# A change to a kernel

A Trainium2 kernel in raw Bass. Each change is traced through the code before it is run; then its result is given, and at the end why.

## The inputs

From the reference program:

~~~python
D_MODEL = 1024
BATCH = 1
SEQ = 256
DEPTH = 2
N_MIXERS = 2
ROPE_THETA = 500000.0
ROT_DIM = 16
Q_BLOCK = 128
NORM_EPS = 1e-6
NEG_INF = -1e30
DA_HEAD_DIM = 64
DA_V_DIM = 2 * DA_HEAD_DIM
DA_HEADS = D_MODEL // DA_V_DIM
NSA_HEAD_DIM = 64
NSA_HEADS = D_MODEL // NSA_HEAD_DIM
NSA_KV_GROUPS = 2
NSA_HEADS_PER_GROUP = NSA_HEADS // NSA_KV_GROUPS
NSA_CMP_BLOCK = 32
NSA_CMP_STRIDE = 16
NSA_CMP_HIDDEN = 4 * NSA_HEAD_DIM
NSA_SEL_BLOCK = 64
NSA_TOP_N = 16
NSA_WINDOW = 512
NSA_FORCE = 1e4
NSA_IN_DIM = NSA_HEADS * NSA_HEAD_DIM + 6 * NSA_KV_GROUPS * NSA_HEAD_DIM + 3 * NSA_HEADS
MOE_GROUPS = 4
MOE_EXPERTS_PER_GROUP = 8
MOE_EXPERTS = MOE_GROUPS * MOE_EXPERTS_PER_GROUP
MOE_TOP_K = 2
MOE_HIDDEN = D_MODEL // 4
GRID_W = 64
ROPE_THETA_2 = 10000.0
EPS = 1e-6
PLE_DIM = 256
MLA_HEADS = 8
MLA_Q_LORA = 256
MLA_KV_LORA = 128
MLA_NOPE = 64
MLA_ROPE = 32
MLA_V = 64
GLA_HEADS = 4
GLA_DK = 64
GLA_DV = 128
GLA_GATE_RANK = 16
GLA_GATE_NORM = 16.0
GLA_CHUNK = 64
def setup_inputs(seed=0):
    out = dict(first_inputs(seed))
    for name, value in second_inputs(seed + 1).items():
        if name != "x":
            out[name + "_2"] = value
    return out
def setup_inputs(seed=0):
    import zlib
    import numpy as np
    out = dict(_drawn_inputs(seed))
    spreads = {}
    factors = {'diff_lambda': 6.576,
     'diff_subln_g': 3.99,
     'nsa_cmp_pos': 8.0,
     'nsa_cmp_b1': 8.0,
     'moe_b_group': 8.0,
     'moe_b_expert': 6.658,
     'mla_q_norm_2': 8.0,
     'mla_kv_norm_2': 8.0,
     'gla_gate_w_fwd_2': 4.258,
     'gla_gate_b_fwd_2': 8.0,
     'gla_gate_w_bwd_2': 4.289,
     'gla_gate_b_bwd_2': 8.0,
     'gla_norm_2': 8.0,
     'gqa_q_norm_2': 8.0,
     'gqa_k_norm_2': 8.0,
     'ple_gate_b_2': 8.0}
    for name, (base, spread) in spreads.items():
        noise = np.random.default_rng([zlib.crc32(name.encode()), seed]).standard_normal(out[name].shape)
        drawn = base * np.exp(spread * noise) if base else spread * noise
        out[name] = __import__('jax').numpy.asarray(drawn.astype(out[name].dtype))
    for name, factor in factors.items():
        out[name] = (out[name] * factor).astype(out[name].dtype)
    return out
~~~

## The kernel

This version passes the check below. Parts that the changes do not touch are left out, as marked.

~~~python
import itertools
import math
from contextlib import ExitStack
import numpy as np
import concourse.bass as bass
from concourse import mybir
F32 = mybir.dt.float32
BF16 = mybir.dt.bfloat16
I32 = mybir.dt.int32
U32 = mybir.dt.uint32
ALU = mybir.AluOpType
ACT = mybir.ActivationFunctionType
AX = mybir.AxisListType.X
P = 128
T = 256
TT = T // P
# ... lines 17 to 28 left out
E1, TOPK, E1_FF = 32, 2, 256
BLK = 32
E1_BLOCKS = (TOPK * T + E1 * (BLK - 1)) // BLK + 1
E1_GROUPS = E1_BLOCKS // 4
E1_FIXED = (0, 8, 16, 24)
E1_LATER = E1_GROUPS - 1
E1_PLACES = 4 * E1_LATER
# ... lines 36 to 38 left out
PACKED = TOPK * T
assert E1_BLOCKS % 4 == 0 and RING == 12 and E1_FIXED[0] == 0 and PACKED == 4 * P
CONST = {}
def _layout():
    at = 0
    for name, n in (("ident", P), ("ones", P), ("mean", P), ("before", P), ("inv_freq", 1),
                    ("ones64", P), ("rot64", P), ("iota", P), ("slots", P), ("tri_f", P), ("tri_b", P),
                    ("slot_col", E1_GROUPS), ("spill", E1), ("first", E1), ("bump", E1), ("limits", T // BLK), ("step", 1),
                    ("chunk", 4), ("fold", 2 * NCMP), ("cmp_ok", TT * NCMP), ("cmp_bd", 2),
                    ("cos_m", T), ("sin_m", T), ("cos_g", T), ("sin_g", T),
                    ("eighth", 48), ("mod8", C)):
        CONST[name] = (at, n)
        at += n
    return at
# ... lines 53 to 62 left out
def shape_constants():
    c = np.zeros((P, N_CONST), np.float32)
    def put(name, a):
        at, n = CONST[name]
        c[:a.shape[0], at:at + n] = a
    def rotation(size, base, half, parts):
        r = np.zeros((P, P), np.float32)
        for b in range(base, parts, size):
            for i in range(half):
                r[b + half + i, b + i] = -1.0
                r[b + i, b + half + i] = 1.0
# ... lines 74 to 85 left out
    lane = BLK * E1_LATER * (i // BLK) + i % BLK
    fixed = BLK * (E1_AWAY + i // BLK) + i % BLK
    put("slots", np.broadcast_to(fixed.astype(np.float32), (P, P)))
    g = np.arange(E1_GROUPS)
    put("slot_col", np.where(g[None, :] == 0, fixed[:, None], lane[:, None] + BLK * (g[None, :] - 1)).astype(np.float32))
    own = np.array([E1_FIXED.index(e) if e in E1_FIXED else -1 for e in range(E1)])
    put("bump", np.broadcast_to(np.where(own < 0, BLK, 0).astype(np.float32), (P, E1)))
    put("first", np.broadcast_to(np.where(own < 0, -BLK, BLK * (E1_AWAY + own)).astype(np.float32), (P, E1)))
    put("spill", np.broadcast_to(np.where(own < 0, 0, -BLK - BLK * (E1_AWAY + own)).astype(np.float32), (P, E1)))
    limits = np.broadcast_to((BLK * np.arange(T // BLK)).astype(np.float32), (E1, T // BLK)).copy()
    limits[list(E1_FIXED), 0] = 2 * T
    put("limits", limits)
    put("chunk", np.broadcast_to((P * np.arange(4)).astype(np.float32), (P, 4)))
    second = np.append(np.where(own < 0, 0, BLK), 0).astype(np.float32)
# ... lines 100 to 125 left out
def program(nc, A, out):
    ctx = ExitStack()
    with ctx:
        sems = {}
        def S(name):
            if name not in sems:
                sems[name] = ctx.enter_context(nc.semaphore(name))
            return sems[name]
        def sb(name, shape, dt=F32):
            return ctx.enter_context(nc.sbuf_tensor(name, shape, dt))
        ps = ctx.enter_context(nc.psum_tensor("ps", [P, 8, 512], F32))
        ring = sb("ring", [P, RING, SLOT])
        cst = sb("cst", [P, N_CST])
        xT = sb("xT", [P, C, T])
        hT = sb("hT", [P, C, T])
        qT = sb("qT", [P, C, T])
        kT = sb("kT", [P, C, T])
        both = sb("both", [P, 2 * 2048 + BLK])
        vt = both[:, 0:2048]
        yT = both[:, 2048:4096].rearrange("p (c t) -> p c t", c=C)
        oT = sb("oT", [P, C, T])
        sqb = sb("sqb", [P, 1024])
        pb = sb("pb", [P, 2, 512])
        ptb = sb("ptb", [P, 2, 512])
        cosd = sb("cosd", [P, 2, T])
        identb = sb("identb", [P, P], BF16)
        trib = sb("trib", [P, P], BF16)
        colsA = sb("colsA", [P, 3, P])
        rows1b = sb("rows1", [P, 1100])
        rows1 = rows1b[0:1, :]
        wrb = sb("wr", [P, 2 * C * 52])
        gwb = sb("gw", [P, 2, T])
        extra = sb("extra", [P, 1536])
        cpad = extra[:, 1280:1536].rearrange("p (k n) -> p k n", k=C)
        mod = sb("mod", [P, 2, 48])
        modA = sb("modA", [P, 5, C])
        st = sb("st", [P, T])
        pn = sb("pn", [P, 512])
        rtmp = sb("rtmp", [P, 512])
        mx = sb("mx", [P, 2, 16])
        coef = sb("coef", [P, 8])
# ... lines 167 to 172 stand in the diff
        Dg, DAg = Dp[:, :, 0:P], Dp[:, :, P:2 * P]
        Cgb = pn[:, :].rearrange("p (b t) -> p b t", b=2)
        Cg = Cgb[:, 0, :]
        Lp = sb("Lp", [P, 2, TT, 4])
        i8 = sb("i8", [P, 2, TT, 8], U32)
        misc = sb("misc", [P, 64])
# ... lines 179 to 183 left out
        def K(name, parts=P):
            at, n = CONST[name]
            return cst[0:parts, at:at + n]
# ... lines 187 to 189 left out
        h_tokk = oT[:, :, :].rearrange("p c t -> p (c t)").rearrange("p (a k q) -> p a k q", a=TT, k=C)
        packed = both[:, 0:4096].rearrange("p (k s) -> p k s", k=C)
        packed_from = bass.AP(packed.tensor, packed.offset, [list(packed.ap[0]), [PACKED, C], [1, PACKED + BLK]])
        xblk = [hT[:, 4 * b:4 * b + 4, :].rearrange("p c t -> p (c t)").rearrange("p (k s) -> p k s", k=C) for b in range(2)]
# ... lines 194 to 204 left out
        const4 = CONST["slots"][0], CONST["slots"][0] + 512
        assert const4[1] + 512 <= CONST["cos_g"][0]
        guests = [[tiles(yT, 0, 4), tiles(yT, 4, 4)],
                  [tiles(cosd, 0, 2), wrb[:, 0:512], rows1b[:, 0:1024]],
                  [tiles(gwb, 0, 2), rtmp[:, :]] + [cst[:, at:at + 512] for at in const4],
# ... lines 210 to 223 left out
        posi = yT[:, 2, :].bitcast(I32)
# ... lines 225 to 238 left out
        R1, at = {}, 0
        for name, n in (("c", 8), ("final_g", 8), ("ln1_g_2", 16), ("ln1_b_2", 16), ("ln2_g_2", 16),
# ... lines 241 to 243 left out
            R1[name] = (at, n)
            at += n
# ... lines 246 to 278 left out
        def copy_to(*pairs, func=ACT.Copy):
# ... lines 280 to 317 left out
        def twice(dst):
            return [(lambda b, g=g: ps[64 * g:64 * g + 64, b, 0:T], dst[64 * half:64 * half + 64, g, :])
                    for g in range(2) for half in range(2)]
# ... lines 321 to 416 left out
        for tt in range(TT):
# ... lines 418 to 429 left out
        def ple_gate_jobs(layer, pairs):
            for s in pairs:
                def ev(bank, s=s):
                    for a in range(2):
                        c0 = T * (2 * s + a)
                        last = nc.scalar.activation(vt[:, c0:c0 + T], ps[:, bank, T * a:T * a + T], ACT.Sigmoid,
                                                    bias=col("ple_gate_b_2", 8 * layer + 2 * s + a))
# ... lines 437 to 515 left out
        def gathered_gain(m, k):
            if m < 2:
                return turned1[:, 0, k:k + 1], turned1[:, 1, k:k + 1]
            return turned2[:, 0, m - 2, k:k + 1], turned2[:, 1, m - 2, k:k + 1]
# ... lines 520 to 568 left out
        def pn_columns(i, c, tt):
            first = next(b for b in pn_batch if i in b)[0] if i < 8 else 8
            at = 0
            for x in range(first, i):
                at += pns[x][0][0].shape[-1] // T * TT * pns[x][1].shape[-1]
            w = pns[i][1].shape[-1]
            return slice(at + (TT * c + tt) * w, at + (TT * c + tt + 1) * w)
# ... lines 576 to 585 left out
        def step(kind, pairs, rows, first=True, last=True, out=None, scale=64 ** -0.5, coef=None, cmp=None):
            steps.append(dict(kind=kind, pairs=pairs, rows=rows, first=first, last=last, out=out, scale=scale,
# ... lines 588 to 597 left out
        for c in range(4):
            step("mla", [(qT[0:96, h, :], kT[0:96, h, :], [vm[:, tt, h, :] for tt in range(TT)])
                         for h in (2 * c, 2 * c + 1)], half_rows, out=oT[:, c, :], scale=96 ** -0.5)
# ... lines 601 to 612 left out
        for k, xs in st_span.items():
            for i, x in enumerate(xs):
# ... lines 615 to 620 left out
                if x["last"] and (at := i) in ADA_STEP.get(k, ()):
                    a = ADA_X[k] + ADA_STEP[k].index(at)
# ... lines 623 to 640 left out
        def stat(x, what):
            a = ("max", "bias", "sum", "coef").index(what)
            return mx[:, x["n"] % 2, 4 * a:4 * a + 4]
        at = [flat(qT)[:, 1024 * d:1024 * d + 1024].rearrange("p (a n) -> p a n", a=8) for d in range(2)]
# ... lines 645 to 658 left out
        rt_lg = rtv(0, 72, a=TT)
        rt_g8, rt_m8, rt_oh4 = rtv(72, 16, a=TT), rtv(88, 16, a=TT), rtv(104, 8, a=TT)
        rt_le, rt_L = rtv(112, 64, a=TT), rtv(304, 64, a=TT)
        rt_oh = rt[:, 176:304].rearrange("p (b a n) -> p b a n", b=2, a=TT)
        rt_c, rt_e, rt_t8 = rtv(432, 20), rtv(452, 8), rtv(460, 8, 32)
        rt_t8b = rtv(1072, 16)
# ... lines 665 to 670 stand in the diff
        rt_new, rt_count = rtv(700, E1_PLACES, 1), rtv(750, E1_PLACES, 1)
# ... lines 672 to 679 stand in the diff
        def _(sp):
            for tt in range(TT):
                sp.dma_start(sq[:, 1024 * tt:1024 * tt + 1024], A["x"][0, P * tt:P * tt + P, :]).then_inc(S("x_in"), 16)
            def load(n, dst, src, wait=True):
                if n >= RING:
# ... lines 685 to 724 left out
            def load_experts1(m):
# ... lines 726 to 728 left out
                def fixed(s):
# ... lines 730 to 732 left out
                def block_at(g, j):
                    q = E1_LATER * j + g - 1
                    return (sp.value_load(ids[0:1, 0, q:q + 1], min_val=0, max_val=E1 - 1),
                            sp.value_load(ids[0:1, 1, q:q + 1], min_val=0, max_val=1))
# ... lines 737 to 740 left out
                for s in range(12):
                    fixed(s)
                sp.wait_ge(S("ids_ready"), m + 1)
                for g in range(1, E1_GROUPS):
                    at = [block_at(g, j) for j in range(4)]
                    for s in range(12):
                        routed(g, s, *at[s % 4])
            def load_experts2(l):
# ... lines 749 to 760 left out
                def load_guests(gs):
                    for g in gs:
                        at = 0
                        for piece in guests[g]:
                            n = piece.shape[-1]
                            sp.dma_start(piece, rows(0, GUESTS[g])[:, at:at + n]).then_inc(S(f"guest{guest_batch(g)}"), 16)
                            at += n
                        assert at == SLOT
# ... lines 769 to 794 left out
                for half in range(2):
                    for s in range(44, 48):
                        n, cols = e2_slot[l, E2_GROUPS - 1, s], slice(1024 * half, 1024 * half + 1024)
                        if half == 0:
                            sp.wait_ge(S("slot_used"), n - RING + 1)
                        sp.dma_start(ring[:, n % RING, cols], rows(E2_GROUPS - 1, s)[:, cols])\
                            .then_inc(S(f"slot{n % RING}" if half else "first_halves"), 16)
# ... lines 802 to 828 left out
        def _(pe):
# ... lines 830 to 869 left out
            def pn_sums(b):
                for i in pn_batch[b]:
# ... lines 872 to 874 left out
                    for c in range(n // T):
                        for tt in range(TT):
                            for a in range(len(srcs)):
                                at = n * a + T * c + P * tt
# ... lines 879 to 881 left out
            def pn_spread(i):
# ... lines 883 to 886 left out
                for c in range(n // T):
                    for tt in range(TT):
                        for h in range(w):
                            at, m = pn_columns(i, c, tt).start + h, P // w
# ... lines 891 to 943 left out
            def router_rows(m, bank, c0):
# ... lines 945 to 947 left out
                if m < 2:
                    mmul(ps[:, bank, c0:c0 + 36], K("ones", 1), rows1[0:1, RB0 + 36 * m:RB0 + 36 * m + 36],
                         start=False, stop=True)
                    for k in range(C):
                        r, at = 32 * (k // 2), 16 - 16 * (k % 2)
# ... lines 953 to 1106 left out
            def turn_heads(s):
# ... lines 1108 to 1110 left out
                for h, tt in itertools.product(range(2), range(TT)):
                    at = P * (2 * s + h)
                    last = tr(ps[:, 6 + s % 2, T * h + P * tt:T * h + P * tt + P], h_tok[:, tt, at:at + P])
# ... lines 1114 to 1119 left out
            def route1(m):
                ada_part(ADA_FIRST + ADA_ROUTER[m], ps[:, 0, 0:T])
                idle_products(1, 4)
                sel = rt_sel(E1)
# ... lines 1124 to 1127 left out
                rank_of(sel, E1, m).then_inc(S("rank_mm"), 1)
# ... lines 1129 to 1153 left out
            def gather():
                for k in range(C):
                    for tt in range(TT):
                        last = mmul(ps[:, 4 + k // 4, P * (k % 4):P * (k % 4) + P], h_tokk[:, tt, k, :],
                                    Dg[:, tt, :], start=(tt == 0), stop=(tt == 1))
                    if k % 4 == 3:
                        last.then_inc(S("xg_mm"), 1)
            def experts1(m):
                n0, ff, g0, x0 = slot_moe[m], E1_FF, E1_GROUPS * m, E1_HALVES * m
# ... lines 1163 to 1174 stand in the diff
                            last = mmul(ps[:, bank + k % 4 // 2, T * (k % 2):T * (k % 2) + T], h_tokk[:, tt, k, :],
# ... lines 1176 to 1192 stand in the diff
                                if k == C - 1:
                                    last.then_inc(S("slot_used"), 1)
                def scatter(g):
                    pe.wait_ge(S("e1_C"), g0 + g + 1)
                    for h in range(2):
# ... lines 1198 to 1209 left out
                def down(g):
                    pe.wait_ge(S("e1_hidT"), g0 + g + 1)
                    w = [slot_of(g, 8 + j) for j in range(4)]
                    for c in range(2):
                        for h in range(2):
                            for j in range(4):
                                last = mmul(ps[32 * j:32 * j + 32, 6 + h, :], hidT[:, c, 32 * j:32 * j + 32],
                                            w[j][:, D * c + 512 * h:D * c + 512 * h + 512],
                                            start=(c == 0), stop=(c == 1))
                                if c == 1 and h == 1:
# ... lines 1220 to 1227 stand in the diff
                        pe.wait_ge(S("Lw_ready"), m + 1)
                        for a in range(4):
                            for tt in range(TT):
                                o0 = T * (a % 2) + P * tt
# ... lines 1232 to 1249 stand in the diff
                l = m - 2
                def slot_of(i, s):
                    if i == 0 and s in GUESTS:
                        g = GUESTS.index(s)
                        gs = guest_batches[guest_batch(g)]
                        pe.wait_ge(S(f"guest{guest_batch(g)}"), 16 * sum(len(guests[x]) for x in gs) * (l + 1))
# ... lines 1256 to 1263 left out
                def spread_deviations():
                    for tt in range(TT):
                        for a, x in enumerate((rstd, away)):
                            last = mmul(ps[:, 7, T * a + P * tt:T * a + P * tt + P],
                                        x[:, tt:tt + 1].to_broadcast([P, P]), ident, start=True, stop=True)
# ... lines 1269 to 1287 left out
                def last_rows():
                    for which, name in enumerate(("ln2_g_2", "ln2_b_2")):
                        if which:
                            pe.wait_ge(S("tail_rows"), 1)
                        for c in range(C):
                            last = mmul(ps[:, 4 + c // 4, P * (c % 4):P * (c % 4) + P],
                                        col(name, C + c).to_broadcast([P, P]), ident, start=True, stop=True)
# ... lines 1295 to 1404 left out
            def gla_updates():
                await_need(pe, ("job", ev_gv[1]))
                pe.wait_ge(S("at_ready"), 2)
                for d in range(2):
                    for h in range(4):
                        c, half = h // 2, h % 2
# ... lines 1411 to 1553 left out
        def _(act):
            func = nc.scalar.activation
            chain = [0]
            def link(ins):
                chain[0] += 1
                ins.then_inc(S("act_chain"), 1)
                act.wait_ge(S("act_chain"), chain[0])
            def ada_row(x, bank):
                act.wait_ge(S("slot_used"), ada_slot(ADA_FIRST + x, 3) + 1)
                func(ada_rows[x], ps[:, bank, 0:T], ACT.Copy).then_inc(S("ada_evac"), 1)
# ... lines 1564 to 1573 left out
            def std(n):
                act.wait_ge(S("sq_mm"), plain(n) + 1)
                w = 64 if n else T
                func(st[:, 0:w], ps[:, 2, 0:w], ACT.Sqrt, bias=eps_col, scale=1.0 / D).then_inc(S("std_ready"), 1)
            def gain(n):
# ... lines 1579 to 1581 left out
                for c in range(GAIN_ACT):
                    if c % 2 == 0:
                        act.wait_ge(S("xn_ready"), 4 * scaled(n) + c // 2 + 1)
                    by, add = gain_of(n, c)
                    if add is None:
                        last = func(dst[:, c, :], dst[:, c, :], ACT.Copy, scale=by)
                    else:
                        last = func(dst[:, c, :], dst[:, c, :], ACT.Identity, scale=by, bias=add)
# ... lines 1590 to 1603 left out
            def pn_roots(b):
                act.wait_ge(S("pn_mm"), pn_batch[b][-1] + 1)
                for size in sorted({pns[i][2] for i in pn_batch[b]}):
# ... lines 1607 to 1609 left out
                    last = func(pn[:, cols], ps[:, 7, cols], ACT.Sqrt, bias=eps_col, scale=1.0 / size)
# ... lines 1611 to 1618 left out
            def exps(x):
# ... lines 1620 to 1623 left out
                for tt, cols in enumerate([slice(0, P), slice(P, P + T)] if x["causal"] else
                                          [slice(0, T), slice(T, 2 * T)]):
                    for u in range(2):
                        a = 2 * tt + u
                        last = func(p[:, u, cols], ps[:, b + u, cols], ACT.Exp, bias=stat(x, "bias")[:, a:a + 1],
                                    scale=x["scale"], accum_out=stat(x, "sum")[:, a:a + 1])
                last.then_inc(S("exp_done"), 1)
            def attention(name):
                xs = st_span[name]
                ada = ADA_STEP.get(name, ())
                def move(x):
# ... lines 1635 to 1638 left out
                    if x["kind"] == "diff":
                        last = func(pt[:, 0, 0:384], ps[:, 6 + n % 2, 0:384], ACT.Copy)
                    elif x["causal"]:
                        last = func(pt[:, :, 0:384], ps[:, 6:8, 0:384], ACT.Copy)
                    else:
                        last = func(pt, ps[:, 6:8, :], ACT.Copy)
# ... lines 1645 to 1649 left out
                for i, x in enumerate(xs):
                    if name == "nsa" or i >= 2:
                        exps(x)
                    if name == "nsa" and i == 0:
                        act.wait_ge(S("sc_sub"), 1)
                        for tt in range(TT):
                            last = func(PC[:, tt, :, 0:NCMP], PC[:, tt, :, 0:NCMP], ACT.Exp, scale=0.125)
# ... lines 1657 to 1659 left out
                    if name == "nsa" and i == 2:
                        act.wait_ge(S("pct_mm"), 1)
                        func(PcT.rearrange("p g t -> p (g t)"), ps[:, o_user["pc"] % 2, :], ACT.Copy)\
# ... lines 1663 to 1670 left out
                if name == "diff":
# ... lines 1672 to 1674 left out
                    func(pn[:, 0:16], pn[:, 0:16], ACT.Sqrt, bias=eps_col, scale=1.0 / P).then_inc(S("pn_std"), 1)
# ... lines 1676 to 1678 left out
            def tokens(m, tt):
# ... lines 1680 to 1682 left out
                rows = h_tokk[:, tt].rearrange("p k q -> p q k"), psf(tok_bank(tt), 2).rearrange("p (q k) -> p q k", k=C)
                if m < 2:
                    last = func(*rows, ACT.Copy, scale=rstd[:, tt:tt + 1])
                else:
                    last = func(*rows, ACT.Identity, scale=rstd[:, tt:tt + 1], bias=away[:, tt:tt + 1])
                if tt == 1:
                    last.then_inc(S("tok_ready"), 1)
            def root(m):
                func(misc[:, 54:55], eps_col, ACT.Sqrt)
                act.wait_ge(S("max_ready"), 2 * m + 1)
                func(rstd, mean_var[:, :, 1], ACT.Sqrt, bias=eps_col).then_inc(S("sum_ready"), 1)
                func(misc[:, 57:58], eps_col, ACT.Exp)
            def route1(m):
                root(m)
                act.wait_ge(S("max_ready"), 2 * m + 2)
                for tt in range(TT):
                    last = func(rt_e[:, 4 * tt:4 * tt + 4], rt_lg[:, tt, 0:4], ACT.Exp, bias=rt_c[:, tt:tt + 1],
# ... lines 1700 to 1706 left out
            def route2(m):
                root(m)
                act.wait_ge(S("max_ready"), 2 * m + 2)
                for tt in range(TT):
                    last = func(affL[:, 0, tt, 0:E2], rt_lg[:, tt, 0:E2], ACT.Exp, bias=rt_c[:, tt:tt + 1],
                                accum_out=rt_c[:, 2 + tt:3 + tt])
                last.then_inc(S("sum_ready"), 1)
                tokens(m, 0)
# ... lines 1715 to 1729 stand in the diff
                        last = func(packed[:, k, T * p:T * p + T], ps[:, bank + c // 2, T * (c % 2):T * (c % 2) + T],
                                    ACT.Identity, scale=by, bias=add)
                    last.then_inc(S("e1_xg_ready"), 1)
                def blocks(g):
                    for j in range(4):
                        q = E1_LATER * j + g - 1
# ... lines 1736 to 1752 stand in the diff
                    act.wait_ge(S("slot_used"), n0 + 12 * g + 12)
                    for h in range(2):
                        func(Yg[:, 512 * h:512 * h + 512], ps[:, 6 + h, :], ACT.Copy).then_inc(S(f"e1_Y{h}"), 1)
            def experts2(m):
                l = m - 2
                def gathered(n):
                    for h in range(2):
                        act.wait_ge(S("xg_mm"), 2 * n - 1 + h)
                        for c in range(4):
                            by, add = gathered_gain(m, 4 * h + c)
                            last = func(xg[:, 4 * h + c, :], ps[:, 4 + h, P * c:P * c + P], ACT.Identity,
                                        scale=by, bias=add)
                        last.then_inc(S("xg_ready"), 1)
                gathered(E2_GROUPS * l + 1)
                for i in range(E2_GROUPS):
                    n = E2_GROUPS * l + i + 1
                    act.wait_ge(S("C_mm"), n)
                    func(Cg[:, :], ps[:, 6, 0:T], ACT.Copy).then_inc(S("C_ready"), 1)
                    if i == 1:
                        act.wait_ge(S("p_mm"), l + 1)
                        func(tiles(hT, 2, 2), ps[:, 7, :], ACT.Copy).then_inc(S("pT_ready"), 1)
# ... lines 1774 to 1780 left out
                    if i + 1 < E2_GROUPS:
                        gathered(n + 1)
                    if final(l, i):
                        for which in range(2):
                            act.wait_ge(S("tail_mm"), which + 1)
                            func(tail_rows[which], psf(4, 2), ACT.Copy).then_inc(S("tail_rows"), 1)
                    act.wait_ge(S("slot_used"), e2_slot[l, i, 47] + 1)
                    for h in range(2):
                        func(Yg2[:, 512 * h:512 * h + 512], ps[:, 6 + h, :], ACT.Copy).then_inc(S(f"Y_ready{h}"), 1)
            def gla_gates():
# ... lines 1791 to 1793 left out
                func(lnb[0], lnb[0], ACT.Exp, scale=-1.0)
                link(func(lnb[1], lnb[1], ACT.Exp, scale=-1.0))
                for d in range(2):
                    func(lnb[d], lnb[d], ACT.Ln, bias=1.0).then_inc(S("ln_ready"), 1)
            def gla_decays():
                for d in range(2):
                    act.wait_ge(S("cum_mm"), d + 1)
                    func(gE[d][0], ps[:, 6 + d, :], ACT.Exp, scale=1.0 / 16.0)
                    func(gE[d][1], ps[:, 6 + d, :], ACT.Exp, scale=-1.0 / 16.0).then_inc(S("e_ready"), 1)
                for d in range(2):
                    act.wait_ge(S("diff_ready"), d + 1)
                    func(gE[d][2], gE[d][2], ACT.Exp, scale=1.0 / 16.0).then_inc(S("el_ready"), 1)
# ... lines 1806 to 1821 left out
            for name in ("gqa_q_norm_2", "gqa_k_norm_2"):
                a, _ = R1[name]
                for half in range(2):
                    param(rowsA[a:a + 1, 1, 64 * half:64 * half + 64], A[name])
            param(rowsA[0:32, 2, :], A["nsa_cmp_pos"].rearrange("l a (j e) d -> (l a j) (e d)", e=2))
            act.dma_start(posi, A["positions"].to_broadcast([P, T])).then_inc(S("others"), 16)
# ... lines 1828 to 1831 left out
            for a in range(4):
                func(pair_dst(xT, a), ps[:, a, :], ACT.Copy).then_inc(S("x_turned"), 1)
            squares(0)
            act.wait_ge(S("cols_mm"), 1)
            func(colsA[:, :, :].rearrange("p a n -> p (a n)"), ps[:, 4, 0:384], ACT.Copy).then_inc(S("cols_ready"), 1)
# ... lines 1837 to 1843 left out
            func(ada_rows01, ps[:, 0, :], ACT.Copy).then_inc(S("ada_evac"), 1)
# ... lines 1845 to 1854 left out
            for s in range(4):
                act.wait_ge(S("pn_mm"), s + 1)
                func(pair_dst(qT, s), ps[:, 6 + s % 2, :], ACT.Copy, scale=coef[:, 2:3]).then_inc(S("pn_sq"), 1)
# ... lines 1858 to 1863 left out
            for m in range(2):
                func(gh[:, m, :], ps[:, 6, 32 * m:32 * m + 30], ACT.Gelu_apprx_tanh, bias=col("nsa_cmp_b1", m))
            for m in range(2):
                for g in range(2):
                    src = ps[:, 6, 64 + 32 * m + NCMP * g:64 + 32 * m + NCMP * g + NCMP]
                    last = func(gh8[:, m, g, :, 0:NCMP],
                                src.rearrange("p (o n) -> p o n", o=1).to_broadcast([P, 8, NCMP]),
                                ACT.Gelu_apprx_tanh, bias=col("nsa_cmp_b1", 2 + m))
# ... lines 1872 to 1874 left out
            func(vt[:, 0:512], ps[:, 7, :], ACT.Copy).then_inc(S("vt_ready"), 1)
            act.wait_ge(S("vt_mm"), 2)
            func(sc_rows.rearrange("p g t -> p (g t)"), ps[:, 6, :], ACT.Copy).then_inc(S("vt_ready"), 1)
# ... lines 1878 to 1921 left out
            func(rstd, mean_var[:, :, 1], ACT.Sqrt, bias=eps_col).then_inc(S("std_ready"), 1)
        @block.vector
        def _(dve):
            V = nc.vector
            chain = [0]
            def link(ins):
                chain[0] += 1
                ins.then_inc(S("dve_chain"), 1)
                dve.wait_ge(S("dve_chain"), chain[0])
# ... lines 1931 to 1939 left out
            def scale(n):
# ... lines 1941 to 1943 left out
                if n:
                    V.reciprocal(st[:, 0:64], st[:, 0:64]).then_inc(S("spread_in"), 1)
                    dve.wait_ge(S("spread_mm"), 1 + plain(n))
                    by = ps[:, 3, 0:T]
                else:
                    link(V.reciprocal(st[:, :], st[:, :]))
                    by = st[:, :]
# ... lines 1951 to 1991 left out
            def router_weights(m, bank=4, c0=128):
# ... lines 1993 to 1996 left out
                by = modA[:, 2 * m + 1, :] if m < 2 else colsA[:, 1, R1["ln1_g_2"][0] + 8 * (m - 2):][:, 0:C]
# ... lines 1998 to 2004 left out
            def gain(n):
                dst = hT if n < 4 else xT
                dve.wait_ge(S("xn_ready"), 4 * scaled(n) + 4)
                for c in range(GAIN_ACT, C):
                    by, add = gain_of(n, c)
# ... lines 2010 to 2061 left out
            def neg_max(x):
                n, b, m = x["n"], 2 + 2 * (x["n"] % 2), stat(x, "max")
                dve.wait_ge(S("s_done"), n + 1)
                if x["causal"]:
                    V.tensor_reduce(m[:, 0:2], ps[:, b:b + 2, 0:P], AX, ALU.max)
                    link(V.tensor_reduce(m[:, 2:4], ps[:, b:b + 2, P:P + T], AX, ALU.max))
                else:
                    link(V.tensor_reduce(m.rearrange("p (t u) -> p u t", t=TT),
                                         ps[:, b:b + 2, :].rearrange("p u (t n) -> p u t n", t=TT), AX, ALU.max))
                V.tensor_scalar(stat(x, "bias"), m, -x["scale"], None, ALU.mult).then_inc(S("nm_ready"), 1)
            def normalise(x):
# ... lines 2073 to 2083 left out
                else:
# ... lines 2085 to 2087 left out
                    for tt, cols in enumerate((slice(0, P), slice(P, P + T)) if x["causal"] else
                                              (slice(0, T), slice(T, 2 * T))):
                        w = cols.stop - cols.start
                        rb = r[:, 2 * tt:2 * tt + 2].rearrange("p (u o) -> p u o", o=1).to_broadcast([P, 2, w])
# ... lines 2092 to 2138 left out
            def route1(m):
                for_sel = rt_sel(E1)
# ... lines 2141 to 2152 left out
                link(V.tensor_tensor(rt_oh4, iota[:, 0:4].rearrange("p (o n) -> p o n", o=1).to_broadcast([P, TT, 4]),
                                     rt_c[:, 8:10].rearrange("p (a o) -> p a o", o=1).to_broadcast([P, TT, 4]),
                                     ALU.is_equal))
                msk = rt_oh4.rearrange("p a (g o) -> p a g o", o=1).to_broadcast([P, TT, 4, 8])
                lm = rt_le.rearrange("p a (g e) -> p a g e", g=4)
# ... lines 2158 to 2160 left out
                for tt in range(TT):
                    last = V.max(rt_m8[:, tt, :], rt_le[:, tt, :])
                link(last)
                for tt in range(TT):
                    last = V.max_index(i8[:, 1, tt, :], rt_m8[:, tt, :], rt_le[:, tt, :])
                V.tensor_tensor(rt_c[:, 4:6], rt_m8[:, :, 1], rt_m8[:, :, 0], ALU.subtract).then_inc(S("v10_ready"), 1)
                link(last)
                link(V.tensor_copy(rt_c[:, 10:14].rearrange("p (a t) -> p t a", a=2), i8[:, 1, :, 0:2]))
                link(V.tensor_tensor(rt_oh.rearrange("p b a n -> p (b a) n"),
                                     iota[:, 0:E1].rearrange("p (o n) -> p o n", o=1).to_broadcast([P, 4, E1]),
                                     rt_c[:, 10:14].rearrange("p (a o) -> p a o", o=1).to_broadcast([P, 4, E1]),
                                     ALU.is_equal))
                V.tensor_tensor(for_sel, rt_oh[:, 0, :, :], rt_oh[:, 1, :, :], ALU.add).then_inc(S("sel_ready"), 1)
# ... lines 2174 to 2176 left out
                link(V.tensor_reduce(rt_nblk, rt_t8, AX, ALU.add))
                V.tensor_scalar(rt_countB, K("ones")[0:32, :], rt_c[0:32, 16:17], None, ALU.mult)
                V.tensor_scalar(rt_nblkB, K("ones")[0:32, :], rt_nblk, None, ALU.mult).then_inc(S("blocks_ready"), 1)
                link(V.scalar_tensor_tensor(rt_shift, rt_nblk, -float(BLK), rt_c[0:32, 16:17], ALU.mult, ALU.add))
                link(V.tensor_tensor(rt_shift, rt_shift, K("step", 32), ALU.add))
                dve.wait_ge(S("rank_mm"), m + 1)
                V.tensor_copy(rt_le, ps[:, 5, 0:128].rearrange("p (a n) -> p a n", a=TT)[:, :, 0:E1])
                link(V.tensor_tensor(rt_rank, ps[:, 5, 0:128].rearrange("p (a n) -> p a n", a=TT)[:, :, 0:E1],
                                     K("bump").rearrange("p (o n) -> p o n", o=1).to_broadcast([P, TT, E1]), ALU.add))
                link(V.tensor_tensor(rt_at, rt_rank, K("first").rearrange("p (o n) -> p o n", o=1)
                                     .to_broadcast([P, TT, E1]), ALU.add))
                dve.wait_ge(S("blocks_mm"), 3 * m + 2)
                link(V.tensor_copy(rt_base, ps[:, 4, 64:131]))
                link(V.tensor_tensor(rt_end, rt_base[0:32, 34:35], rt_nblk, ALU.add))
# ... lines 2191 to 2196 stand in the diff
                link(V.tensor_tensor(rt_at, rt_at, rt_rank, ALU.add))
                for a in range(2):
# ... lines 2199 to 2205 stand in the diff
                link(V.tensor_tensor(rt_new[:, 1:E1_PLACES], rt_count[:, 1:E1_PLACES], rt_count[:, 0:E1_PLACES - 1],
                                     ALU.not_equal))
                link(V.memset(rt_new[:, 0:E1_PLACES:E1_LATER], 1.0))
                V.scalar_tensor_tensor(ids[0:1, 1, :], iota[0:1, 0:E1_PLACES], rt_base[0:1, 32:33], rt_new,
                                       ALU.is_lt, ALU.mult)
                link(V.scalar_tensor_tensor(rt_count, iota[0:1, 0:E1_PLACES], float(BLK), ps[0:1, 4, 400:400 + E1_PLACES],
# ... lines 2212 to 2227 stand in the diff
                link(V.tensor_tensor(rt_c[:, 14:16], rt_c[:, 14:16], rt_c[:, 2:4], ALU.mult))
                link(V.reciprocal(Lw[:, 2, :], rt_c[:, 14:16]))
                V.tensor_tensor(Lw[:, 3, :], Lw[:, 2, :], rt_c[:, 6:8], ALU.mult).then_inc(S("Lw_ready"), 1)
                if m == 0:
                    ada_vectors(1, 1, 1, ps[:, 5, 0:T], 3)
# ... lines 2233 to 2235 left out
            def route2(m):
                deviation(m)
                logits(m)
                link(V.tensor_reduce(rt_c[:, 4:6], rt_lg[:, :, 0:E2], AX, ALU.max))
# ... lines 2240 to 2255 left out
                dve.wait_ge(S("rank_mm"), m + 1)
                rk = ps[:, 5, 0:128].rearrange("p (a n) -> p a n", a=TT)[:, :, 0:E2]
                link(V.scalar_tensor_tensor(affL[:, 1, :, 0:E2], rk, 1.0, sel, ALU.add, ALU.mult))
            def dispatch1(half):
                for tt, c in itertools.product(range(TT), range(2)):
                    d, n = Dk[half][:, tt, P * c:P * c + P], 2 * half + c
# ... lines 2262 to 2282 stand in the diff
                    if (m, g) in LATE_ROUTER:
                        router_weights(LATE_ROUTER[m, g], 1, 256)
                    V.tensor_tensor(hid[:, 0:ff], sg[:, 0:ff], ps[:, 1, 0:ff], ALU.mult).then_inc(S("e1_hid"), 1)
                    dve.wait_ge(S("e1_hT_mm"), g0 + g + 1)
                    V.tensor_copy(hidT[:, 0:2, :].rearrange("p c s -> p (c s)"), ps[:, 6, 0:ff])\
                        .then_inc(S("e1_hidT"), 1)
                    if g == 0:
                        dve.wait_ge(S("lr_ready"), m + 1)
# ... lines 2291 to 2302 left out
            def dispatch2(l, e):
                def blocks(x):
                    return x.rearrange("p (j s) -> p j s", j=4)
                def column(a, tt):
                    return affL[:, a, tt, e:e + 4].rearrange("p (j o) -> p j o", o=1).to_broadcast([P, 4, 32])
                io = iota[:, 1:33].rearrange("p (o s) -> p o s", o=1).to_broadcast([P, 4, 32])
                for tt in range(TT):
                    last = V.tensor_tensor(blocks(Dg[:, tt, :]), io, column(1, tt), ALU.is_equal)
# ... lines 2311 to 2354 left out
            def last_norm():
# ... lines 2356 to 2365 left out
                for tt in range(TT):
                    for h in range(2):
                        cols = slice(512 * h, 512 * h + 512)
                        last = V.scalar_tensor_tensor(h_tok[:, tt, cols], ps[:, 2 * tt + h, :], mean_var[:, tt, 0:1],
                                                      tail_rows[0][:, cols], ALU.subtract, ALU.mult)
# ... lines 2371 to 2378 left out
            def gla_stage():
                for d in range(2):
                    dve.wait_ge(S("ln_ready"), d + 1)
                    V.scalar_tensor_tensor(la[d].rearrange("p a n -> p (a n)"), psf(4 + d), 0.0, lnb[d],
                                           ALU.min, ALU.subtract).then_inc(S("la_ready"), 1)
                for d in range(2):
# ... lines 2385 to 2388 left out
                    lb = gdec[d][:, 0, :].rearrange("p (n o) -> p n o", o=1).to_broadcast([P, 8, 64])
                    V.tensor_copy(gdec[d][:, 1, :], gE[d][0].rearrange("p (n l) -> p n l", l=64)[:, :, last_tok])
                    V.tensor_tensor(gE[d][2].rearrange("p (n l) -> p n l", l=64), lb, cum, ALU.subtract)\
# ... lines 2392 to 2399 left out
                for d in range(2):
                    dve.wait_ge(S("at_mm"), d + 1)
                    V.tensor_copy(kdt[d].rearrange("p a n -> p (a n)"), ps[:, 2 + d, :])
                    tri = K("tri_f" if d == 0 else "tri_b").rearrange("p (o n) -> p o n", o=1).to_broadcast([P, 8, P])
                    V.tensor_tensor(at[d], psf(4 + 2 * d, 2).rearrange("p (a n) -> p a n", a=8), tri, ALU.mult)\
# ... lines 2405 to 2453 left out
            V.tensor_scalar(trib[:, :], K("before"), -NEG, None, ALU.mult)
# ... lines 2455 to 2458 left out
            V.tensor_reduce(misc[0:1, 2:4], pr, AX, ALU.add).then_inc(S("lam_part"), 1)
# ... lines 2460 to 2540 left out
            def mask_compressed():
# ... lines 2542 to 2547 left out
                V.tensor_tensor(PCf, PCf, rt[:, 440:472].rearrange("p (h o) -> p h o", o=1).to_broadcast([P, 32, NCMP]),
                                ALU.subtract).then_inc(S("sc_sub"), 1)
            def weigh_compressed():
# ... lines 2551 to 2560 left out
                V.tensor_tensor(PCf, PCf, rt[:, 480:512].rearrange("p (h o) -> p h o", o=1)
                                .to_broadcast([P, 32, NCMP]), ALU.mult).then_inc(S("pc_ready"), 1)
# ... lines 2563 to 2631 left out
~~~

## The check

Each version is built for the chip and then run in the instruction-level simulator with its race detector on. The run must end, and the outputs must be finite and agree with the reference within bounds. A version can fail by a data race, a semaphore race, a deadlock, NaN or inf, wrong values, a read of memory that it has not written, or a refusal by the build. The simulator fills memory that was never written with NaN and refuses most reads of bytes that still belong to an earlier tile.

## Change 1, to the kernel above

~~~diff
--- before.py
+++ after.py
@@ -167,6 +167,7 @@
         gates = sb("gates", [P, TT, 48])
         rt = sb("rt", [P, 1100])
         ids = sb("ids", [1, 3, E1_PLACES], I32)
+        fixed_at = sb("fixed_at", [1, 4], I32)
         Lw = sb("Lw", [P, 4, TT])
         affL = sb("affL", [P, 2, TT, E2 + 4])
         Dp = sb("Dp", [P, TT, 2 * P])
@@ -665,6 +666,7 @@
         rt_nblk, rt_nblkB, rt_base, rt_cmp = rtv(468, 1, 32), rtv(470, P, 32), rtv(600, 67), rtv(916, E1_PLACES, 32)
         rt_done, rt_end, rt_shift, rt_countB = rtv(304, E1_PLACES, 32), rtv(350, 1, 32), rtv(352, 1, 32), rtv(690, P, 32)
         rt_pos = rtv(1048, 4)
+        rt_pr = rt_le
         rt_ohat = rt[:, 690:818].rearrange("p (b a n) -> p b a n", b=2, a=TT)
         rt_rank, rt_over, rt_at = rtv(820, 64, a=TT), rtv(884, 32), rtv(980, 64, a=TT)
         rt_selT, rt_m8e = rtv(700, T, E2), rtv(960, 8, E2)
@@ -672,8 +674,9 @@
         def rt_sel(n):
             return rtv(368, TT * n, a=TT)
         D0 = st[:, :].rearrange("p (a n) -> p a n", a=TT)
-        E1_HALVES = 6
-        E1_DISPATCHES = 3
+        E1_HALVES = 4
+        E1_DISPATCHES = 2
+        E1_MOVES = E1_LATER + 2
         LATE_ROUTER = {(0, 2): 2, (0, 4): 3}
         block = ctx.enter_context(nc.Block())
         @block.sync
@@ -1163,12 +1166,6 @@
                 def slot_of(g, s):
                     slot_in(n0 + 12 * g + s)
                     return ring[:, (n0 + 12 * g + s) % RING, :]
-                def gather_first(half, bank):
-                    for k in range(4 * half, 4 * half + 4):
-                        for tt in range(TT):
-                            last = mmul(ps[:, bank, P * (k % 4):P * (k % 4) + P], h_tokk[:, tt, k, :],
-                                        D0[:, tt, :], start=(tt == 0), stop=(tt == 1))
-                    last.then_inc(S("e1_xg_mm"), 1)
                 def gather_half(p, half, bank):
                     for k in range(4 * half, 4 * half + 4):
                         for tt in range(TT):
@@ -1176,17 +1173,14 @@
                                         Dk[p][:, tt, :], start=(tt == 0), stop=(tt == 1))
                     last.then_inc(S("e1_xg_mm"), 1)
                 def gate_up(g):
-                    if g:
-                        pe.wait_ge(S("e1_xs"), E1_LATER * m + g)
-                    else:
-                        pe.wait_ge(S("e1_xg_ready"), x0 + 1)
+                    pe.wait_ge(S("e1_xs"), E1_MOVES * m + (g + 2 if g else 1))
                     for a in range(2):
                         if a == 1 and (m, g) in LATE_ROUTER:
                             router_rows(LATE_ROUTER[m, g], 1, 256)
                         w = [slot_of(g, 4 * a + j) for j in range(4)]
                         for k in range(C):
                             if g == 0 and a == 0 and k == 4:
-                                pe.wait_ge(S("e1_xg_ready"), x0 + 2)
+                                pe.wait_ge(S("e1_xs"), E1_MOVES * m + 2)
                             for j in range(4):
                                 last = mmul(ps[32 * j:32 * j + 32, a, 0:ff], xblk[g % 2][:, k, 32 * j:32 * j + 32],
                                             w[j][:, ff * k:ff * k + ff], start=(k == 0), stop=(k == C - 1))
@@ -1220,8 +1214,12 @@
                                     last.then_inc(S("slot_used"), 1)
                 pe.wait_ge(S("tok_ready"), m + 1)
                 pe.wait_ge(S("e1_D"), E1_DISPATCHES * m + 1)
-                gather_first(0, 0)
-                gather_first(1, 6)
+                gather_half(0, 0, 6)
+                pe.wait_ge(S("e1_D"), E1_DISPATCHES * m + 2)
+                gather_half(1, 0, 2)
+                gather_half(0, 1, 0)
+                pe.wait_ge(S("e1_xg_ready"), x0 + 1)
+                gather_half(1, 1, 6)
                 for g in range(E1_GROUPS):
                     gate_up(g)
                     if g == 0:
@@ -1232,18 +1230,9 @@
                                 last = mmul(ps[:, 2 + a // 2, o0:o0 + P], Lw[:, a, tt:tt + 1].to_broadcast([P, P]), ident,
                                             start=True, stop=True)
                         last.then_inc(S("lr_mm"), 1)
-                        pe.wait_ge(S("e1_D"), E1_DISPATCHES * m + 2)
-                        gather_half(0, 0, 4)
                     if g:
                         scatter(g - 1)
                     hidden_T(g)
-                    if g == 0:
-                        gather_half(0, 1, 0)
-                        pe.wait_ge(S("e1_D"), E1_DISPATCHES * m + 3)
-                        pe.wait_ge(S("lr_ready"), m + 1)
-                        gather_half(1, 0, 2)
-                        pe.wait_ge(S("e1_xg_ready"), x0 + 3)
-                        gather_half(1, 1, 4)
                     down(g)
                 scatter(E1_GROUPS - 1)
             def experts2(m):
@@ -1715,15 +1704,8 @@
                 tokens(m, 1)
             def experts1(m):
                 n0, ff, x0 = slot_moe[m], E1_FF, E1_HALVES * m
-                def gathered_first(half, bank):
-                    act.wait_ge(S("e1_xg_mm"), x0 + half + 1)
-                    for c in range(4):
-                        by, add = gathered_gain(m, 4 * half + c)
-                        last = func(xblk[0][:, 4 * half + c, :], ps[:, bank, P * c:P * c + P],
-                                    ACT.Identity, scale=by, bias=add)
-                    last.then_inc(S("e1_xg_ready"), 1)
                 def gathered(p, half, bank):
-                    act.wait_ge(S("e1_xg_mm"), x0 + 2 * p + half + 3)
+                    act.wait_ge(S("e1_xg_mm"), x0 + 2 * half + p + 1)
                     for c in range(4):
                         k = 4 * half + c
                         by, add = gathered_gain(m, k)
@@ -1736,17 +1718,22 @@
                         at = act.value_load(ids[0:1, 2, q:q + 1], min_val=0, max_val=PACKED)
                         last = func(xblk[g % 2][:, :, 32 * j:32 * j + 32], packed_from[:, :, bass.ds(at, BLK)], ACT.Copy)
                     last.then_inc(S("e1_xs"), 1)
-                gathered_first(0, 0)
-                gathered_first(1, 6)
+                for half in range(2):
+                    gathered(0, half, (6, 0)[half])
+                    gathered(1, half, (2, 6)[half])
+                    act.wait_ge(S("e1_xg_ready"), x0 + 2 * half + 2)
+                    act.wait_ge(S("fixed_ready"), m + 1)
+                    for j in range(4):
+                        at = act.value_load(fixed_at[0:1, j:j + 1], min_val=0, max_val=PACKED)
+                        last = func(xblk[0][:, 4 * half:4 * half + 4, 32 * j:32 * j + 32],
+                                    packed_from[:, 4 * half:4 * half + 4, bass.ds(at, BLK)], ACT.Copy)
+                    last.then_inc(S("e1_xs"), 1)
                 for g in range(E1_GROUPS):
                     act.wait_ge(S("slot_used"), n0 + 12 * g + 4)
                     func(sg[:, 0:ff], ps[:, 0, 0:ff], ACT.Silu).then_inc(S("e1_sg"), 1)
                     if g == 0:
                         act.wait_ge(S("lr_mm"), m + 1)
                         func(sqb[:, :], psf(2, 2), ACT.Copy).then_inc(S("lr_ready"), 1)
-                        for p, half, bank in ((0, 0, 4), (0, 1, 0), (1, 0, 2), (1, 1, 4)):
-                            gathered(p, half, bank)
-                        act.wait_ge(S("e1_xg_ready"), x0 + E1_HALVES)
                         act.wait_ge(S("ids_ready"), m + 1)
                     if g + 1 < E1_GROUPS:
                         blocks(g + 1)
@@ -2191,6 +2178,19 @@
                 V.tensor_scalar(rt_done, iota[0:32, 0:E1_PLACES], rt_end, None, ALU.is_ge)
                 V.tensor_scalar(rt_cmp, iota[0:32, 0:E1_PLACES], rt_base[0:32, 34:35], None, ALU.is_ge)\
                     .then_inc(S("blocks_ready"), 1)
+                link(V.tensor_tensor(rt_pr, rt_le,
+                                     rt_base[:, 35:67].rearrange("p (o n) -> p o n", o=1).to_broadcast([P, TT, E1]), ALU.add))
+                for a in range(2):
+                    last = V.tensor_tensor(rt_ohat[:, a, :, :], rt_oh[:, a, :, :], rt_pr, ALU.mult)
+                link(last)
+                link(V.tensor_reduce(rt_pos.rearrange("p (b a) -> p b a", b=2), rt_ohat, AX, ALU.add))
+                link(V.tensor_tensor(Lp[:, :, :, :].rearrange("p b a n -> p (b a) n"),
+                                     rt_pos.rearrange("p (b o) -> p b o", o=1).to_broadcast([P, 2 * TT, 4]),
+                                     K("chunk").rearrange("p (o n) -> p o n", o=1).to_broadcast([P, 2 * TT, 4]),
+                                     ALU.subtract))
+                V.tensor_copy(fixed_at[0:1, :], rt_base[0:1, 35:67:8]).then_inc(S("fixed_ready"), 1)
+                dispatch1(0)
+                dispatch1(1)
                 link(V.scalar_tensor_tensor(rt_over, rt_base[:, 0:E1], float(BLK), K("spill"), ALU.mult, ALU.add))
                 over = rt_over.rearrange("p (o n) -> p o n", o=1).to_broadcast([P, TT, E1])
                 link(V.scalar_tensor_tensor(rt_rank, rt_rank, float(BLK), over, ALU.is_ge, ALU.mult))
@@ -2199,7 +2199,6 @@
                     last = V.tensor_tensor(rt_ohat[:, a, :, :], rt_oh[:, a, :, :], rt_at, ALU.mult)
                 link(last)
                 link(V.tensor_reduce(Lw[:, 0:2, :], rt_ohat, AX, ALU.add))
-                dispatch_first()
                 dve.wait_ge(S("blocks_mm"), 3 * m + 3)
                 V.tensor_scalar(ids[0:1, 0, :], ps[0:1, 4, 256:256 + E1_PLACES], -1.0, None, ALU.add)
                 link(V.tensor_copy(rt_count, ps[0:1, 4, 256:256 + E1_PLACES]))
@@ -2212,16 +2211,6 @@
                                             ALU.mult, ALU.add))
                 V.tensor_scalar(ids[0:1, 2, :], rt_count, float(BLK), float(PACKED), ALU.add, ALU.min)\
                     .then_inc(S("ids_ready"), 1)
-                link(V.tensor_tensor(rt_rank, rt_le,
-                                     rt_base[:, 35:67].rearrange("p (o n) -> p o n", o=1).to_broadcast([P, TT, E1]), ALU.add))
-                for a in range(2):
-                    last = V.tensor_tensor(rt_oh[:, a, :, :], rt_oh[:, a, :, :], rt_rank, ALU.mult)
-                link(last)
-                link(V.tensor_reduce(rt_pos.rearrange("p (b a) -> p b a", b=2), rt_oh, AX, ALU.add))
-                link(V.tensor_tensor(Lp[:, :, :, :].rearrange("p b a n -> p (b a) n"),
-                                     rt_pos.rearrange("p (b o) -> p b o", o=1).to_broadcast([P, 2 * TT, 4]),
-                                     K("chunk").rearrange("p (o n) -> p o n", o=1).to_broadcast([P, 2 * TT, 4]),
-                                     ALU.subtract))
                 dve.wait_ge(S("sum_ready"), 2 * m + 2)
                 dve.wait_ge(S("e1_ready"), m + 1)
                 link(V.tensor_scalar(rt_c[:, 14:16], rt_c[:, 6:8], 1.0, None, ALU.add))
@@ -2262,21 +2251,12 @@
                     link(V.tensor_scalar(d, iota, Lp[:, 0, tt, n:n + 1], None, ALU.is_equal))
                     last = V.scalar_tensor_tensor(d, iota, Lp[:, 1, tt, n:n + 1], d, ALU.is_equal, ALU.add)
                 last.then_inc(S("e1_D"), 1)
-            def dispatch_first():
-                fixed = K("slots")
-                for tt in range(TT):
-                    link(V.tensor_scalar(D0[:, tt, :], fixed, Lw[:, 0, tt:tt + 1], None, ALU.is_equal))
-                    last = V.scalar_tensor_tensor(D0[:, tt, :], fixed, Lw[:, 1, tt:tt + 1], D0[:, tt, :],
-                                                  ALU.is_equal, ALU.add)
-                last.then_inc(S("e1_D"), 1)
             def combine1(g):
                 at = K("slot_col")[:, g:g + 1]
                 link(V.scalar_tensor_tensor(rtmp[:, :], rows_of[:, 0, :], at, rows_of[:, 1, :], ALU.is_equal, ALU.mult))
                 V.tensor_tensor(Cgb[:, g % 2, :], rtmp[:, 0:T], rtmp[:, T:2 * T], ALU.add).then_inc(S("e1_C"), 1)
             def experts1(m):
                 n0, ff, g0, x0 = slot_moe[m], E1_FF, E1_GROUPS * m, E1_HALVES * m
-                dispatch1(0)
-                dispatch1(1)
                 for g in range(E1_GROUPS):
                     dve.wait_ge(S("e1_sg"), g0 + g + 1)
                     dve.wait_ge(S("slot_used"), n0 + 12 * g + 8)
~~~

### Trace

1. Hunks in order.
 - `fixed_at` [1,4] int32 is new.
 - `rt_pr = rt_le` is an alias at rt columns 112:176.
 - `E1_HALVES` goes 6→4, `E1_DISPATCHES` 3→2, and `E1_MOVES = E1_LATER + 2` is new.
 - PE loses `gather_first`. `gate_up` now waits on `e1_xs`, no longer on `e1_xg_ready`. The four `gather_half` calls move before the group loop, on banks 6, 2, 0, 6, and the PE waits inside group 0 go.
 - ACT loses `gathered_first`. `gathered` waits by a new count, and block 0 is copied out of `packed` by `fixed_at` in two halves, each raising `e1_xs`.
 - DVE computes `rt_pr`, `rt_pos`, `Lp`, `fixed_at` and both `dispatch1` calls earlier, in `route1`. `dispatch_first` and the late position block go.

2. Constants. `E1_BLOCKS` = (512+992)//32+1 = 48, groups 12, `E1_LATER` 11, `E1_PLACES` 44, `E1_MOVES` 13. ACT raises `e1_xs` twice for group 0 and once for each of groups 1 to 11, so 13 per m. `gate_up(0)` waits 13m+1 and 13m+2, `gate_up(1)` 13m+3, `gate_up(5)` 13m+7, `gate_up(11)` 13m+13. The counts agree.

3. `e1_D`: `dispatch1(0)` and `dispatch1(1)` give two per m. PE waits 2m+1 before `gather_half(0, 0, 6)` and 2m+2 before `gather_half(1, 0, 2)`. `Dk[1]` is first read after the second wait. Agrees.

4. `e1_xg_mm`: PE emits (p,half) = (0,0), (1,0), (0,1), (1,1), values 4m+1 to 4m+4. ACT waits `x0 + 2 * half + p + 1`: 1, 2, 3, 4 in the same order. Both sides use the same banks: 6, 2, 0, 6. `gathered` raises `e1_xg_ready` four times. ACT's self-waits at `x0 + 2 * half + 2` are 2 and 4, each after its own increments. No cycle appears here.

5. DVE scratch. Does the early block destroy something needed later? `rt_le` holds the raw rank and is added in place. `rt_rank` was already formed from PSUM and is not written by the block. `rt_oh` is no longer multiplied in place, so the later `Lw` computation still sees one-hots. `rt_ohat` (690:818) is reduced through a `link` before its second write. `rt_new` and `rt_count`, inside that range, are written after the second reduce. `rt_countB` shares 690:818 on 32 partitions; both the old and new `rt_ohat` writes come after the wait on `blocks_mm` 3m+2. The PE lines that read `rt_countB` are left out, but the move crosses no wait. `rt_pos` at 1048:1052 touches neither `rt_at` (980:1044) nor `rt_t8b` (from 1072).

6. `fixed_at`: source `rt_base[0:1, 35:67:8]` has columns 35, 43, 51, 59, four elements, the bases of experts 0, 8, 16, 24. A linked copy earlier wrote `rt_base`. `fixed_ready` is raised by the copy, and ACT waits m+1 before `value_load`. Both operands lie in SBUF on partition 0, legal for VectorE. The new tensor adds 16 bytes of payload in a partition.

7. Window reads. `packed_from[:, 0:4, at:at+32]` for half 0 can run past 512 for k=3 into the k=4 area, which ACT itself fills later. Those columns are slack beyond the last slot. Earlier contents of `both` lie there; their producers are partly left out, so nothing is concluded.

8. PSUM banks. `gather_half` with bank b covers b and b+1, since it writes `bank + k % 4 // 2`. Calls occupy 6/7, 2/3, 0/1, 6/7. Is the second use of 6/7 ordered? PE waits `e1_xg_ready` x0+1, raised after `gathered(0, 0)` has read 6/7. That closes it.

9. Banks 2/3 next. `gathered(1, 0)` reads them before the first `e1_xs`. The `Lw` product writes 2/3 after `gate_up(0)`, which has waited for both `e1_xs` values. The removed `lr_ready` wait on PE matters for `scatter(0)`, whose output lines are left out: it waits `e1_C` g0+1, and that increment belongs to `combine1` after DVE waits `lr_ready`. Ordered through DVE as far as printed.

10. Banks 0/1. Their contents come from `gather_half(0, 1, 0)`, features k=4 to 7. Their reader is `gathered(1's half, bank 0)`, written `gathered(0, half, (6, 0)[half])` with half=1. In ACT's program that call stands after the half-0 copies and therefore after `last.then_inc(S("e1_xs"), 1)`, value 13m+1.
 PE then runs `gate_up(0)`: `pe.wait_ge(S("e1_xs"), E1_MOVES * m + (g + 2 if g else 1))`, met at 13m+1. With a=0 it issues k=0..3, four j each, into `ps[32 * j:32 * j + 32, a, 0:ff]`, which is bank 0, columns 0:256, all partitions, starting with `start=(k == 0)`.

11. Is there another wait before those sixteen matmuls? Before them PE has waited only on `e1_xg_ready` x0+1, which ACT's `gathered(0, 0)` meets; `gathered(0, 1)` raises x0+3. `slot_of` reaches `slot_in`, whose body is left out; as used it gates on weight arrival and takes no ACT count. The wait for 13m+2 comes at `k == 4`, after k=0..3 have been written. `gathered(0, 1)` needs `e1_xg_mm` 4m+3, raised before `gather_half(1, 1, 6)`; that says when ACT may read, never that it has read.

12. Concrete run at m=0. ACT raises `e1_xs` to 1. PE, having issued its last gather, writes bank 0 columns 0:256. ACT meanwhile starts the half-1 activation c=0, reading bank 0 columns 0:256, and c=1, reading columns 256:512 of the same bank. Nothing orders the pair. The Trainium skill's PSUM page states that a TensorE write and a ScalarE read of one bank and quadrant at once is a collision raising an error, and that the reader mostly gets wrong data. Here the very bytes overlap too, so late reading also puts gate sums into packed feature 4.
 The removed code put half 1 in bank 6 and half 0 in bank 0, so its first wait covered bank 0. The new assignment reverses that while keeping the early start.

13. The second half of 6/7: `gathered(1, 1)` reads it before 13m+2, and `hidden_T(0)` and `down(0)` come after that wait. Bank 1 is first written at a=1, also after it. Only bank 0 is exposed.

14. Weighing: semaphore counts, dispatch order, scratch reuse and `fixed_at` hold in the printed lines. The early start of `gate_up(0)` into bank 0 against ACT's read of half 1 has no ordering edge, on every schedule. Wrong values could follow from it, but the unordered pair is met first. The forecast is a data race on PSUM bank 0.

Verdict before the run: it fails with a data race (chance of passing: 4 in 100).

### Result

The version failed with a data race.

~~~text
PsumBankConflict: PSUM bank conflict (core 0): PE WRITE(ps) and the earlier Activation READ(ps) both use PSUM bank 0, partitions 0-31, and nothing orders them: the earlier instruction is Activation instruction #143 and engine PE is only synchronized with Activation instructions through #141.
Prior Instruction I-13170 : ACT Activation out=[dt.float32@both_set+2560:[[4128, 128], [1, 256]]] in=[dt.float32@ps_set+256:[[4096, 128], [1, 256]], dt.float32@rows1_set+1037:[[1100, 128], [1, 1]], dt.float32@rows1_set+1029:[[1100, 128], [1, 1]], 0] func=ActivationFunctionType.Identity 
Current Instruction I-5387 :  PE Matmult wait:S[slot3]>=80 out=[dt.float32@ps_set:[[4096, 32], [1, 256]]] in=[dt.float32@ring_set:[[24576, 128], [1, 256]], dt.float32@hT_set:[[2048, 128], [1, 32]]] start_tensor_calc=True stop_tensor_calc=False tile_size=(128, 32) tile_position=(0, 0) 
~~~

## Trying a fix

Steps 10 to 12 found this fault: PE's I-5387 is the first `gate_up(0)` product, and Activation's I-13170 is the half-1 read of bank 0 from column 256. The repair has to put bank 0 in half 0, so 0/1 and 2/3 are exchanged on both engines.

~~~diff
--- before.py
+++ after.py
@@ -1217,6 +1217,6 @@
                 gather_half(0, 0, 6)
                 pe.wait_ge(S("e1_D"), E1_DISPATCHES * m + 2)
-                gather_half(1, 0, 2)
-                gather_half(0, 1, 0)
+                gather_half(1, 0, 0)
+                gather_half(0, 1, 2)
                 pe.wait_ge(S("e1_xg_ready"), x0 + 1)
                 gather_half(1, 1, 6)
@@ -1720,6 +1720,6 @@
                     last.then_inc(S("e1_xs"), 1)
                 for half in range(2):
-                    gathered(0, half, (6, 0)[half])
-                    gathered(1, half, (2, 6)[half])
+                    gathered(0, half, (6, 2)[half])
+                    gathered(1, half, (0, 6)[half])
                     act.wait_ge(S("e1_xg_ready"), x0 + 2 * half + 2)
                     act.wait_ge(S("fixed_ready"), m + 1)
~~~

ACT now finishes with bank 0 before the first `e1_xs`, which `gate_up(0)` awaits. Banks 2/3 and 6/7 are read before the second; their next PE writes follow it. Every count stays, and 6/7 is still reused behind `x0 + 1`. Both exchanged gathers follow the same PE waits as before. What remains is a fault the early stop hid, likely in left-out lines: window contents, the moved dispatch's buffers, or later scatter banks. The chance is good. Chance of passing: 83 in 100.

The patched version passed the check.

The run confirms that exchanging 0/1 with 2/3 on both engines cures the fault; the patched version was not run on a chip. The try's "has to" is too strong: taking the wait for 13m+2 before the first product of `gate_up(0)` would also order the pair, but it would give up the early start; that was not run. No wait was added, and the early start of `gate_up(0)` is kept. The four changed calls were tested only together. The forecast's guesses at left-out lines did not come true in this check.

## Why change 1 failed

The deciding rule is from the Trainium skill's PSUM page: PSUM is to be guarded by bank × quadrant, not by address. Before the change, `gate_up(0)` waited for `e1_xg_ready` at `x0 + 1`, which `gathered_first(0, 0)` raised once it had read bank 0.

A chip could be harmed wherever the two accesses overlap in time: the page reports `PSUM_COLLISION` and mostly wrong reads, and c=0 shares the written bytes.

The trace in hindsight. The forecast before the run of change 1 was right. Steps 10 to 12 decided it, with the right bank, engines and count; the message names c=1 where step 12 began with c=0.

Step 7 is false in "Those columns are slack beyond the last slot": the row pitch is 512, so for k=3 a window with `at` above 480 reads k=4's first columns; the 32 spare columns follow k=7 only. ACT later overwrites those columns in `gathered(0, 1, 2)`. The patched version adds no wait there and passes, so the check does not need one.

Step 5 is false in "the move crosses no wait": the position block moved ahead of `dve.wait_ge(S("blocks_mm"), 3 * m + 3)`, and the `dispatch1` calls also ahead of the waits on `sum_ready` and `e1_ready`. The patched version keeps that move, which settles the doubt for the check.

Step 11 is false in "only": PE had also waited on `tok_ready` and on `e1_D`. Neither is raised after ACT's half-1 read of bank 0, so the conclusion stands. Step 1 is too wide in "the PE waits inside group 0 go": the `Lw_ready` wait stays, and so does a wait at `k == 4`, now on `e1_xs`.

Steps 5, 9 and 11 leaned partly on left-out lines.

To carry over. When a wait is split so that a consumer starts on the first half, check that every earlier access by another engine to a PSUM bank and quadrant that the consumer writes before the second wait is ordered before that write, by the first wait or by another.
